# A change to a kernel

A Trainium2 kernel in Tile. Each change is traced through the code before it is run; then its result is given, and at the end why.

## The inputs

From the reference program:

~~~python
D_MODEL = 2048
BATCH = 1
SEQ = 256
DEPTH = 1
CHUNK = 64
N_BRANCH = 4
W_BRANCH = 1024
NORM_EPS = 1e-6
CONV_WIDTH = 3
RWKV_HEAD = 64
RWKV_HEADS = W_BRANCH // RWKV_HEAD
DECAY_LORA = 64
AAA_LORA = 64
RWKV_LN_EPS = 64e-5
FOX_HEAD = 64
FOX_HEADS = W_BRANCH // FOX_HEAD
Q_BLOCK = 128
POOL_WINDOWS = (2, 4, 8, 16)
POOL_GROUPS = len(POOL_WINDOWS)
POOL_GROUP_W = W_BRANCH // POOL_GROUPS
SHIFT_W = 3 * W_BRANCH + DECAY_LORA + AAA_LORA
IN_SIZES = (
    4 * W_BRANCH,
    SHIFT_W, W_BRANCH,
    3 * W_BRANCH, FOX_HEADS, W_BRANCH,
    W_BRANCH, W_BRANCH,
    N_BRANCH * D_MODEL,
)
N_IN = sum(IN_SIZES)
kernel_name = 'hybrid_gated_stream_encoder'
_first_inputs = setup_inputs
_narrow_inputs = setup_inputs
~~~

The reference program's inputs, by name, type and shape:

~~~text
x: float32 [1, 256, 2048]
norm_g: float32 [1, 2048]
w_in: float32 [1, 2048, 22672]
b_merge: float32 [1, 4, 2048]
conv_w: float32 [1, 3, 1024]
rwkv_mu: float32 [1, 3200]
rwkv_w0: float32 [1, 1024]
rwkv_w2: float32 [1, 64, 1024]
rwkv_a0: float32 [1, 1024]
rwkv_a2: float32 [1, 64, 1024]
rwkv_kk: float32 [1, 1024]
rwkv_ka: float32 [1, 1024]
rwkv_rk: float32 [1, 16, 64]
rwkv_ln_g: float32 [1, 1024]
rwkv_ln_b: float32 [1, 1024]
fox_bf: float32 [1, 16]
pool_w: float32 [1, 4, 256, 256]
pool_scale: float32 [1, 1024]
w_branch: float32 [1, 4, 1024, 2048]
w_out: float32 [1, 2048, 2048]
final_g: float32 [2048]
~~~

## The kernel

This version passes the check below.

~~~python
from contextlib import ExitStack
import numpy as np
import concourse.bass as bass
import concourse.tile as tile
from concourse import mybir
from concourse._compat import with_exitstack
F32 = mybir.dt.float32
F32R = mybir.dt.float32r
I32 = mybir.dt.int32
AF = mybir.ActivationFunctionType
ALU = mybir.AluOpType
AX = mybir.AxisListType
PSUM = bass.MemoryType.PSUM
P = 128
T = 256
NB = 2
D = 2048
W = 1024
CH = 512
HALF = 512
KG = 2
H = 64
NH = 8
NPAIR = 4
NORM_EPS = 1e-6
LN_EPS = 64e-5
POOL_WINDOWS = (2, 4, 8, 16)
DECAY = float(np.exp(-0.5))
NEG = -1e30
O_A = 0
O_B = 4096
O_LORA = O_B + 3072
O_BG = 7296
O_C = 8320
O_CF = 11392
O_CG = 11408
O_D = 12432
O_DG = 13456
O_M = 14480
_CONST_COLS = [
    ("ident", 128),
    ("cmat", 128),
    ("tri", 128),
    ("ones", 128),
    ("sel", 2),
    ("rmask", 256),
    ("cmask", 384),
    ("eye32", 256),
]
_COFF = {}
_n = 0
for _name, _w in _CONST_COLS:
    _COFF[_name] = (_n, _n + _w)
    _n += _w
N_CONST = _n
def make_constants():
    i = np.arange(P)[:, None]
    t = np.arange(P)[None, :]
    c = {}
    c["ident"] = (i == t)
    c["cmat"] = (i <= t).astype(np.float32) - (i <= P // 2 - 1)
    c["tri"] = (i <= t)
    c["ones"] = np.ones((P, P))
    c["sel"] = np.concatenate([(i >= P // 2), (i < P // 2)], axis=1)
    c["rmask"] = np.concatenate([(i < t), (i <= t)], axis=1)
    caus = np.where(i >= t, 0.0, NEG)
    c["cmask"] = np.concatenate([caus, np.zeros((P, P)), caus], axis=1)
    slot = np.arange(P) % 32
    rep = slot // NH
    ii = np.arange(32)[None, :, None]
    cc = np.arange(8)[None, None, :]
    c["eye32"] = (ii == rep[:, None, None] * 8 + cc).reshape(P, 256)
    consts = np.concatenate([np.asarray(c[n], np.float32).reshape(P, w) for n, w in _CONST_COLS], axis=1)
    s = np.arange(T)[:, None]
    t = np.arange(T)[None, :]
    bands = []
    for win in POOL_WINDOWS:
        band = ((s <= t) & (s > t - win)).astype(np.float32) / np.minimum(t + 1, win) - (s == t)
        bands.append(band[:P])
        bands.append(band[P:, P:])
    bands = np.concatenate(bands, axis=1).astype(np.float32)
    return np.ascontiguousarray(consts), np.ascontiguousarray(bands)
@with_exitstack
def kernel_body(
    ctx: ExitStack,
    tc: tile.TileContext,
    x: bass.AP,
    norm_g: bass.AP,
    w_in: bass.AP,
    b_merge: bass.AP,
    conv_w: bass.AP,
    rwkv_mu: bass.AP,
    rwkv_w0: bass.AP,
    rwkv_w2: bass.AP,
    rwkv_a0: bass.AP,
    rwkv_a2: bass.AP,
    rwkv_kk: bass.AP,
    rwkv_ka: bass.AP,
    rwkv_rk: bass.AP,
    rwkv_ln_g: bass.AP,
    rwkv_ln_b: bass.AP,
    fox_bf: bass.AP,
    pool_w: bass.AP,
    pool_scale: bass.AP,
    w_branch: bass.AP,
    w_out: bass.AP,
    final_g: bass.AP,
    consts: bass.AP,
    bands: bass.AP,
    out: bass.AP,
):
    nc = tc.nc
    v = nc.vector
    sc = nc.scalar
    gp = nc.gpsimd
    x_v = x[0].rearrange("(b p) d -> p b d", p=P)
    out_v = out[0].rearrange("(b p) d -> p b d", p=P)
    w_in_v = w_in[0].rearrange("(k p) n -> p k n", p=P)
    w_out_v = w_out[0].rearrange("(k p) n -> p k n", p=P)
    w_br_v = [w_branch[0, n].rearrange("(k p) n -> p k n", p=P) for n in range(4)]
    pers = ctx.enter_context(tc.tile_pool(name="pers", bufs=1))
    wpool = ctx.enter_context(tc.tile_pool(name="wpool", bufs=1))
    bc_pool = ctx.enter_context(tc.tile_pool(name="bc", bufs=3))
    ynat = ctx.enter_context(tc.tile_pool(name="ynat", bufs=1))
    wk = ctx.enter_context(tc.tile_pool(name="wk", bufs=1))
    ps_main = ctx.enter_context(tc.tile_pool(name="ps_main", bufs=3, space=PSUM))
    ps_ex = ctx.enter_context(tc.tile_pool(name="ps_ex", bufs=2, space=PSUM))
    def psum_ex(tag, shape=(P, 512)):
        return ps_ex.tile(list(shape), F32, name="ps_" + tag, tag=tag, bufs=1 if tag == "z" else 2)
    cst = pers.tile([P, N_CONST], F32, name="cst")
    sc.dma_start(out=cst, in_=consts)
    def K(name):
        lo, hi = _COFF[name]
        return cst[:, lo:hi]
    ident = K("ident")
    def bcast(src, n=CH):
        t = bc_pool.tile([P, n], F32, name="bcrow", tag="bcrow")
        gp.dma_start(out=t, in_=src.unsqueeze(0).to_broadcast([P, n]))
        return t
    def mid(t):
        return t.unsqueeze(1).to_broadcast([P, NB, t.shape[-1]])
    def flat(t):
        return t.rearrange("p a b -> p (a b)")
    xh = pers.tile([P, D // P, T], F32R, name="xh")
    xl = pers.tile([P, D // P, T], F32R, name="xl")
    rstd = pers.tile([P, NB], F32, name="rstd")
    rstd8 = pers.tile([P, NB], F32, name="rstd8")
    ngT = pers.tile([P, D // P], F32, name="ngT")
    ones1 = pers.tile([P, 1], F32, name="ones1")
    gp.memset(ones1, 1.0)
    rw_stack = ExitStack()
    xin = rw_stack.enter_context(tc.tile_pool(name="xin", bufs=1))
    ss = xin.tile([P, NB, 4], F32, name="ss")
    ssum = xin.tile([P, NB], F32, name="ssum")
    ng16 = xin.tile([16, P], F32, name="ng16")
    sc.dma_start(out=ng16, in_=norm_g[0].rearrange("(k p) -> k p", p=P))
    for q in range(4):
        xt = xin.tile([P, NB, CH], F32, name=f"x{q}")
        nc.sync.dma_start(out=xt, in_=x_v[:, :, q * CH:(q + 1) * CH])
        if q == 0:
            tp = psum_ex("c")
            nc.tensor.transpose(tp[:, 0:16], ng16, ident[:16, :16])
            v.tensor_copy(out=ngT, in_=tp[:, 0:16])
        for k2 in range(2):
            tp = psum_ex("c" if k2 else "r")
            for j in range(2):
                for b in range(NB):
                    c0 = (2 * k2 + j) * P
                    nc.tensor.transpose(tp[:, j * T + b * P:j * T + (b + 1) * P], xt[:, b, c0:c0 + P], ident)
            for j in range(2):
                k = q * 4 + k2 * 2 + j
                s = tp[:, j * T:(j + 1) * T]
                sc.activation(out=xh[:, k, :], in_=s, func=AF.Copy, scale=ngT[:, k:k + 1])
                v.scalar_tensor_tensor(out=xl[:, k, :], in0=s, scalar=ngT[:, k:k + 1],
                                       in1=xh[:, k, :].bitcast(F32), op0=ALU.mult, op1=ALU.subtract)
        for b in range(NB):
            sq = xin.tile([P, CH], F32, name="sq", bufs=2)
            sc.activation(out=sq, in_=xt[:, b, :], func=AF.Square, accum_out=ss[:, b, q:q + 1])
    v.tensor_reduce(out=ssum, in_=ss, axis=AX.X, op=ALU.add)
    v.tensor_scalar(out=ssum, in0=ssum, scalar1=1.0 / D, scalar2=NORM_EPS, op0=ALU.mult, op1=ALU.add)
    sc.activation(out=ssum, in_=ssum, func=AF.Sqrt)
    v.reciprocal(out=rstd, in_=ssum)
    v.tensor_scalar(out=rstd8, in0=rstd, scalar1=float(H) ** -0.5, scalar2=None, op0=ALU.mult)
    def products(ps, sth, stl, wh, wl, k0, nk, n):
        for b in range(NB):
            cols = slice(b * P, (b + 1) * P)
            o = ps[b][:, :n]
            for j in range(KG):
                k = k0 + j
                h, l = wh[:, j, :n], wl[:, j, :n]
                nc.tensor.matmul(o, lhsT=sth[:, k, cols], rhs=h, start=k == 0, stop=False)
                nc.tensor.matmul(o, lhsT=sth[:, k, cols], rhs=l, start=False, stop=False)
                nc.tensor.matmul(o, lhsT=stl[:, k, cols], rhs=h, start=False, stop=k == nk - 1)
    def new_ps():
        return [ps_main.tile([P, CH], F32, name="psm", tag="psm") for b in range(NB)]
    def chunk(ranges, nk, sth, stl):
        ps = new_ps()
        n = sum(r[2] for r in ranges)
        for g in range(nk // KG):
            with tc.high_priority():
                raw = wpool.tile([P, KG, CH], F32, name="raw", bufs=4)
                at = 0
                for wv, c0, w in ranges:
                    nc.sync.dma_start(out=raw[:, :, at:at + w], in_=wv[:, g * KG:(g + 1) * KG, c0:c0 + w])
                    at += w
                wh = wpool.tile([P, KG, CH], F32R, name="wh", bufs=3)
                wl = wpool.tile([P, KG, CH], F32R, name="wl", bufs=3)
                sc.activation(out=wh[:, :, :n], in_=raw[:, :, :n], func=AF.Copy)
                v.tensor_tensor(out=wl[:, :, :n], in0=raw[:, :, :n], in1=wh[:, :, :n].bitcast(F32),
                                op=ALU.subtract)
            products(ps, sth, stl, wh, wl, g * KG, nk, n)
        return ps
    def chunk_in(c0, n=CH):
        return chunk([(w_in_v, c0, n)], D // P, xh, xl)
    def evac(dst, ps, scale=rstd):
        for b in range(NB):
            sc.activation(out=dst[:, b, :], in_=ps[b], func=AF.Copy, scale=scale[:, b:b + 1])
    def silu_psum(dst, ps):
        for b in range(NB):
            sg = wk.tile([P, CH], F32, name="sg", bufs=2)
            sc.activation(out=sg, in_=ps[b], func=AF.Sigmoid, scale=rstd[:, b:b + 1])
            v.scalar_tensor_tensor(out=dst[:, b, :], in0=ps[b], scalar=rstd[:, b:b + 1], in1=sg,
                                   op0=ALU.mult, op1=ALU.mult)
    def shift(dst, src, n):
        gp.memset(dst[0:n, 0, :], 0.0)
        gp.dma_start(out=dst[n:112 + n], in_=src[0:112])
        gp.dma_start(out=dst[112 + n:P], in_=src[112:P - n])
        gp.dma_start(out=dst[0:n, 1, :], in_=src[P - n:P, 0, :])
    rw_stack.close()
    yb = ynat.tile([P, NB, W], F32, name="yb")
    yc = ynat.tile([P, NB, W], F32, name="yc")
    rw = rw_stack.enter_context(tc.tile_pool(name="rw", bufs=1))
    wa = rw.tile([P, W], F32, name="wa")
    gp.dma_start(out=wa[0:64, :], in_=rwkv_w2[0])
    gp.dma_start(out=wa[64:128, :], in_=rwkv_a2[0])
    GB = rw.tile([P, NH, 256], F32, name="GB")
    GK = [rw.tile([P, 256], F32, name=f"GK{i}") for i in range(2)]
    UF = rw.tile([P, NH, P], F32, name="UF")
    XC = rw.tile([P, NH, 64], F32, name="XC")
    T1 = rw.tile([P, NH, 64], F32, name="T1")
    SB = rw.tile([P, NPAIR, P], F32, name="SB")
    for t in (GB, GK[0], GK[1], UF, XC, T1, SB):
        gp.memset(t, 0.0)
    rmask = K("rmask").bitcast(I32)
    def heads(t):
        return t.rearrange("p b (h d) -> p (b h) d", d=H)
    def hbc(t):
        return t.unsqueeze(2).to_broadcast([P, t.shape[1], H])
    def rwkv_prep(hf, u):
        c = slice(hf * HALF, (hf + 1) * HALF)
        for i, t in enumerate(u):
            pv = rw.tile([P, NB, HALF], F32, name="pv", tag="pv")
            shift(pv, t, 1)
            mu = bcast(rwkv_mu[0, i * W + hf * HALF:i * W + (hf + 1) * HALF])
            v.tensor_tensor(out=pv, in0=pv, in1=t, op=ALU.subtract)
            v.tensor_tensor(out=pv, in0=pv, in1=mid(mu), op=ALU.mult)
            v.tensor_tensor(out=t, in0=t, in1=pv, op=ALU.add)
        r, k, _ = u
        s = rw.tile([P, NB, HALF], F32, name="s", tag="s")
        a = rw.tile([P, NB, HALF], F32, name="a", tag="a")
        for dst, rows, base in ((s, slice(0, 64), rwkv_w0), (a, slice(64, 128), rwkv_a0)):
            b0 = bcast(base[0, c])
            for b in range(NB):
                lps = psum_ex("r")
                nc.tensor.matmul(lps, lhsT=loraT[rows, b * P:(b + 1) * P], rhs=wa[rows, c], start=True, stop=True)
                v.tensor_tensor(out=dst[:, b, :], in0=lps, in1=b0, op=ALU.add)
            sc.activation(out=flat(dst), in_=flat(dst), func=AF.Sigmoid)
        kk = rw.tile([P, NB, HALF], F32, name="kk", tag="kk")
        kkb = bcast(rwkv_kk[0, c])
        v.tensor_tensor(out=kk, in0=k, in1=mid(kkb), op=ALU.mult)
        tmp = rw.tile([P, NB, HALF], F32, name="pv", tag="pv")
        v.tensor_tensor(out=tmp, in0=kk, in1=kk, op=ALU.mult)
        n2 = rw.tile([P, NB * NH], F32, name="n2")
        v.tensor_reduce(out=n2, in_=heads(tmp), axis=AX.X, op=ALU.add)
        v.tensor_scalar(out=n2, in0=n2, scalar1=1e-24, scalar2=None, op0=ALU.max)
        sc.activation(out=n2, in_=n2, func=AF.Sqrt)
        v.reciprocal(out=n2, in_=n2)
        v.tensor_tensor(out=heads(kk), in0=heads(kk), in1=hbc(n2), op=ALU.mult)
        kab = bcast(rwkv_ka[0, c])
        v.scalar_tensor_tensor(out=tmp, in0=a, scalar=-1.0, in1=mid(kab), op0=ALU.add, op1=ALU.mult)
        v.scalar_tensor_tensor(out=k, in0=tmp, scalar=1.0, in1=k, op0=ALU.add, op1=ALU.mult)
        v.tensor_tensor(out=a, in0=a, in1=kk, op=ALU.mult)
        rkb = bcast(rwkv_rk[0].rearrange("h d -> (h d)")[c])
        tmp = rw.tile([P, NB, HALF], F32, name="pv", tag="pv")
        v.tensor_tensor(out=tmp, in0=r, in1=k, op=ALU.mult)
        v.tensor_tensor(out=tmp, in0=tmp, in1=mid(rkb), op=ALU.mult)
        bon = rw.tile([P, NB * NH], F32, name="bon")
        v.tensor_reduce(out=bon, in_=heads(tmp), axis=AX.X, op=ALU.add)
        fps = psum_ex("r")
        fs = rw.tile([P, NPAIR], F32, name="fs")
        for p in range(NPAIR):
            for b in range(NB):
                nc.tensor.matmul(fps[:, p:p + 1], lhsT=s[:, b, p * P:(p + 1) * P], rhs=K("sel")[:, b:b + 1],
                                 start=(b == 0), stop=(b == NB - 1))
        sc.activation(out=fs, in_=fps[:, 0:NPAIR], func=AF.Exp, scale=-DECAY)
        return s, a, kk, bon, fs
    def rwkv_block(hf, b, u, prep):
        r, k, vv = (t[:, b, :] for t in u)
        s, a, kk = (t[:, b, :] for t in prep[:3])
        bon, fs = prep[3:]
        c = slice(hf * HALF, (hf + 1) * HALF)
        lps = psum_ex("r")
        nc.tensor.matmul(lps, lhsT=K("cmat"), rhs=s, start=True, stop=True)
        e1 = rw.tile([P, HALF], F32, name="e1")
        e2 = rw.tile([P, HALF], F32, name="e2")
        e0 = rw.tile([P, HALF], F32, name="e0")
        v.tensor_tensor(out=e0, in0=lps, in1=s, op=ALU.subtract)
        sc.activation(out=e1, in_=lps, func=AF.Exp, scale=-DECAY)
        sc.activation(out=e2, in_=lps, func=AF.Exp, scale=DECAY)
        sc.activation(out=e0, in_=e0, func=AF.Exp, scale=-DECAY)
        v.tensor_tensor(out=kk, in0=kk, in1=e0, op=ALU.mult)
        v.tensor_tensor(out=r, in0=r, in1=e1, op=ALU.mult)
        v.scalar_tensor_tensor(out=a, in0=a, scalar=-1.0, in1=e2, op0=ALU.mult, op1=ALU.mult)
        v.tensor_tensor(out=k, in0=k, in1=e2, op=ALU.mult)
        GT = rw.tile([P, NPAIR, 512], F32, name="GT")
        for p in range(NPAIR):
            tp = psum_ex("r")
            for j, t in enumerate((kk, r, a, k)):
                nc.tensor.transpose(tp[:, j * P:(j + 1) * P], t[:, p * P:(p + 1) * P], ident)
            sc.activation(out=GT[:, p, :], in_=tp, func=AF.Copy)
        ZY = rw.tile([P, 2, NH, H], F32, name="ZY")
        for h2 in range(0, NH, 4):
            zy = psum_ex("z")
            for h in range(h2, h2 + 4):
                p, r0 = h // 2, (h % 2) * H
                rows = slice(r0, r0 + H)
                gps = psum_ex("r")
                nc.tensor.matmul(gps[:, 0:256], lhsT=GT[rows, p, 256:384], rhs=GT[rows, p, 0:256],
                                 start=True, stop=True)
                nc.tensor.matmul(gps[:, 256:512], lhsT=GT[rows, p, 384:512], rhs=GT[rows, p, 0:256],
                                 start=True, stop=True)
                v.copy_predicated(out=GB[:, h, :], mask=rmask, data=gps[:, 0:256])
                gk = GK[h % 2]
                v.copy_predicated(out=gk, mask=rmask, data=gps[:, 256:512])
                vh = vv[:, h * H:(h + 1) * H]
                j = (h - h2) * H
                nc.tensor.matmul(zy[:, j:j + H], lhsT=gk[:, 0:P], rhs=vh, start=True, stop=True)
                nc.tensor.matmul(zy[:, 256 + j:256 + j + H], lhsT=gk[:, P:2 * P], rhs=vh, start=True, stop=True)
            sc.activation(out=ZY[:, :, h2:h2 + 4, :],
                          in_=zy.rearrange("p (a h d) -> p a h d", a=2, d=H), func=AF.Copy)
        MT = rw.tile([P, 32, 32], F32, name="MT")
        for q in range(4):
            qs = slice(32 * q, 32 * q + 32)
            src = GB[qs, :, 32 * q:32 * q + 32].rearrange("p u t -> p t u")
            src = src.unsqueeze(2).to_broadcast([32, 32, 4, NH])
            v.transpose(out=MT[qs].rearrange("p t (r u) -> p t r u", u=NH), in_=src)
        gp.memset(MT.rearrange("p a b -> p (a b)")[:, 0:1024:33], 1.0)
        UQ = rw.tile([P, 32, 8], F32, name="UQ")
        gp.tensor_copy(out=flat(UQ), in_=K("eye32"))
        for i in range(30, -1, -1):
            n = 32 - i
            tm = rw.tile([P, 8, 32], F32, name="tm", bufs=2)
            v.tensor_tensor(out=tm[:, :, 0:n], in0=UQ[:, i:32, :].rearrange("p j c -> p c j"),
                            in1=MT[:, i:32, i].unsqueeze(1).to_broadcast([P, 8, n]), op=ALU.mult)
            v.tensor_reduce(out=UQ[:, i, :], in_=tm[:, :, 0:n], axis=AX.X, op=ALU.add)
        for q in range(4):
            qs = slice(32 * q, 32 * q + 32)
            dst = UF[qs, :, 32 * q:32 * q + 32].rearrange("p u (r c) -> p c r u", c=8)
            v.transpose(out=dst, in_=UQ[qs].rearrange("p i c -> p c i"))
        for q in (0, 2):
            qs = slice(32 * q, 32 * q + 32)
            v.transpose(out=XC[qs, :, 16 * q:16 * q + 32], in_=UF[qs, :, 32 * q:32 * q + 32])
        tps = psum_ex("r")
        for h in range(NH):
            nc.tensor.matmul(tps[:, h * 64:(h + 1) * 64], lhsT=GB[:, h, 0:P], rhs=XC[:, h, :], start=True, stop=True)
        tv = tps.rearrange("p (h d) -> p h d", d=64)
        v.tensor_copy(out=T1[32:64, :, 0:32], in_=tv[32:64, :, 0:32])
        v.tensor_copy(out=T1[96:128, :, 32:64], in_=tv[96:128, :, 32:64])
        tps = psum_ex("r")
        for h in range(NH):
            uodd = UF[:, h, :].rearrange("p (a b) -> p a b", b=64)[:, :, 32:64]
            nc.tensor.matmul(tps[0:64, h * 64:(h + 1) * 64], lhsT=T1[:, h, :], rhs=uodd, start=True, stop=True)
        tv = tps.rearrange("p (h d) -> p h d", d=64)
        v.tensor_copy(out=UF[0:32, :, 32:64], in_=tv[0:32, :, 0:32])
        v.tensor_copy(out=UF[64:96, :, 96:128], in_=tv[32:64, :, 32:64])
        z = ZY[:, 0].rearrange("p h d -> p (h d)")
        y = ZY[:, 1].rearrange("p h d -> p (h d)")
        if b > 0:
            for j, dst in ((0, z), (1, y)):
                sps = psum_ex("r")
                for p in range(NPAIR):
                    nc.tensor.matmul(sps[:, p * P:(p + 1) * P], lhsT=GT[:, p, j * P:(j + 1) * P],
                                     rhs=SB[:, p, :], start=True, stop=True)
                v.tensor_tensor(out=dst, in0=sps, in1=dst, op=ALU.add)
        ub = rw.tile([P, HALF], F32, name="e2")
        tb = rw.tile([P, HALF], F32, name="e0")
        ups = psum_ex("r")
        for h in range(NH):
            hs = slice(h * H, (h + 1) * H)
            nc.tensor.matmul(ups[:, hs], lhsT=UF[:, h, :], rhs=z[:, hs], start=True, stop=True)
        sc.activation(out=ub, in_=ups, func=AF.Copy)
        ups = psum_ex("r")
        for h in range(NH):
            hs = slice(h * H, (h + 1) * H)
            nc.tensor.matmul(ups[0:64, hs], lhsT=GB[0:64, h, 64:128], rhs=ub[0:64, hs], start=True, stop=True)
        v.tensor_copy(out=tb[64:128, :], in_=ups[0:64, :])
        ups = psum_ex("r")
        for h in range(NH):
            hs = slice(h * H, (h + 1) * H)
            nc.tensor.matmul(ups[64:128, hs], lhsT=UF[64:128, h, 64:128], rhs=tb[64:128, hs], start=True, stop=True)
        v.tensor_tensor(out=ub[64:128, :], in0=ups[64:128, :], in1=ub[64:128, :], op=ALU.add)
        if b == 0:
            sps = psum_ex("r")
            for p in range(NPAIR):
                pc = slice(p * P, (p + 1) * P)
                nc.tensor.matmul(sps[:, pc], lhsT=a[:, pc], rhs=ub[:, pc], start=True, stop=False)
                nc.tensor.matmul(sps[:, pc], lhsT=k[:, pc], rhs=vv[:, pc], start=False, stop=True)
            sv = sps.rearrange("p (a d) -> p a d", d=P)
            for j in range(2):
                rs = slice(64 * j, 64 * j + 64)
                v.tensor_tensor(out=SB[rs, :, rs], in0=sv[rs, :, rs],
                                in1=fs[rs].unsqueeze(2).to_broadcast([64, NPAIR, 64]), op=ALU.mult)
        ups = psum_ex("r")
        for h in range(NH):
            hs = slice(h * H, (h + 1) * H)
            nc.tensor.matmul(ups[:, hs], lhsT=GB[:, h, P:2 * P], rhs=ub[:, hs], start=True, stop=True)
        v.tensor_tensor(out=y, in0=ups, in1=y, op=ALU.add)
        y3 = ZY[:, 1]
        st = rw.tile([P, NH], F32, name="st")
        var = rw.tile([P, NH], F32, name="var")
        t = rw.tile([P, HALF], F32, name="e1")
        t3 = t.rearrange("p (h d) -> p h d", d=H)
        v.tensor_reduce(out=st, in_=y3, axis=AX.X, op=ALU.add)
        v.tensor_scalar(out=st, in0=st, scalar1=1.0 / H, scalar2=None, op0=ALU.mult)
        v.tensor_tensor(out=y3, in0=y3, in1=hbc(st), op=ALU.subtract)
        v.tensor_tensor(out=t, in0=y, in1=y, op=ALU.mult)
        v.tensor_reduce(out=var, in_=t3, axis=AX.X, op=ALU.add)
        v.tensor_scalar(out=var, in0=var, scalar1=1.0 / H, scalar2=LN_EPS, op0=ALU.mult, op1=ALU.add)
        sc.activation(out=var, in_=var, func=AF.Sqrt)
        v.reciprocal(out=var, in_=var)
        v.tensor_tensor(out=y3, in0=y3, in1=hbc(var), op=ALU.mult)
        lg = bcast(rwkv_ln_g[0, c])
        v.tensor_tensor(out=y, in0=y, in1=lg, op=ALU.mult)
        lb = bcast(rwkv_ln_b[0, c])
        v.tensor_tensor(out=y, in0=y, in1=lb, op=ALU.add)
        v.tensor_tensor(out=t3, in0=vv.rearrange("p (h d) -> p h d", d=H),
                        in1=hbc(bon[:, b * NH:(b + 1) * NH]), op=ALU.mult)
        v.tensor_tensor(out=y, in0=y, in1=t, op=ALU.add)
        v.tensor_tensor(out=yb[:, b, c], in0=yb[:, b, c], in1=y, op=ALU.mult)
    cq = pers.tile([P, NB, 16], F32, name="cq")
    loraT = pers.tile([P, T], F32, name="loraT")
    def lora_and_forget(lu, cf):
        lp = wk.tile([P, NB, P], F32, name="qk", bufs=2)
        shift(lp, lu, 1)
        mub = bcast(rwkv_mu[0, 3072:3200], 128)
        v.tensor_tensor(out=lp, in0=lp, in1=lu, op=ALU.subtract)
        v.tensor_tensor(out=lp, in0=lp, in1=mid(mub), op=ALU.mult)
        v.tensor_tensor(out=lu, in0=lu, in1=lp, op=ALU.add)
        sc.activation(out=lu[:, :, 0:64], in_=lu[:, :, 0:64], func=AF.Tanh)
        tp = psum_ex("r")
        for b in range(NB):
            nc.tensor.transpose(tp[:, b * P:(b + 1) * P], lu[:, b, :], ident)
        v.tensor_copy(out=loraT, in_=tp[:, 0:T])
        bfb = bcast(fox_bf[0], 16)
        v.tensor_tensor(out=cf, in0=cf, in1=mid(bfb), op=ALU.add)
        fa = wk.tile([P, NB, 16], F32, name="fa")
        sc.activation(out=fa, in_=cf, func=AF.Abs)
        sc.activation(out=fa, in_=fa, func=AF.Exp, scale=-1.0)
        sc.activation(out=fa, in_=fa, func=AF.Ln, bias=ones1)
        v.tensor_scalar(out=cf, in0=cf, scalar1=0.0, scalar2=None, op0=ALU.min)
        v.tensor_tensor(out=cf, in0=cf, in1=fa, op=ALU.subtract)
        tp = psum_ex("c")
        nc.tensor.matmul(tp[:, 0:16], lhsT=K("tri"), rhs=cf[:, 0, :], start=True, stop=True)
        v.tensor_copy(out=cq[:, 0, :], in_=tp[:, 0:16])
        tp = psum_ex("c")
        nc.tensor.matmul(tp[:, 0:16], lhsT=K("tri"), rhs=cf[:, 1, :], start=True, stop=False)
        nc.tensor.matmul(tp[:, 0:16], lhsT=K("ones"), rhs=cf[:, 0, :], start=False, stop=True)
        v.tensor_copy(out=cq[:, 1, :], in_=tp[:, 0:16])
    def fox_inputs(hf):
        c0 = O_C + hf * HALF
        qk = []
        for j, (nm, scl) in enumerate((("qa", rstd8), ("ka", rstd))):
            t = wk.tile([P, NB, NH, H + 2], F32, name=nm)
            ps = chunk_in(c0 + j * W)
            for b in range(NB):
                sc.activation(out=t[:, b, :, 0:H], in_=ps[b].rearrange("p (h d) -> p h d", d=H),
                              func=AF.Copy, scale=scl[:, b:b + 1])
            one, cc = (H + 1, H) if j == 0 else (H, H + 1)
            gp.memset(t[:, :, :, one], 1.0)
            v.tensor_scalar(out=t[:, :, :, cc], in0=cq[:, :, hf * NH:(hf + 1) * NH],
                            scalar1=1.0 if j == 0 else -1.0, scalar2=None, op0=ALU.mult)
            qk.append(t)
        vt = wk.tile([P, NB, HALF], F32, name="va")
        evac(vt, chunk_in(c0 + 2 * W))
        silu_psum(yc[:, :, hf * HALF:(hf + 1) * HALF], chunk_in(O_CG + hf * HALF))
        return qk[0], qk[1], vt
    def fox_head(hf, h, qa, ka, vt):
        R = H + 2
        tp = psum_ex("c")
        for j, t in enumerate((qa, ka)):
            for b in range(NB):
                nc.tensor.transpose(tp[0:R, j * T + b * P:j * T + (b + 1) * P], t[:, b, h, :], ident)
        qk = wk.tile([R, 2 * T], F32, name="qk", bufs=2)
        sc.activation(out=qk, in_=tp[0:R, :], func=AF.Copy)
        lg = psum_ex("c")
        nc.tensor.matmul(lg[:, 0:P], lhsT=qk[:, 0:P], rhs=qk[:, T:T + P], start=True, stop=True)
        nc.tensor.matmul(lg[:, P:3 * P], lhsT=qk[:, P:2 * P], rhs=qk[:, T:2 * T], start=True, stop=True)
        pt = wk.tile([P, 3 * P], F32, name="pt", bufs=2)
        v.tensor_tensor(out=pt, in0=lg[:, 0:3 * P], in1=K("cmask"), op=ALU.add)
        mx = wk.tile([P, NB], F32, name="mx", bufs=2)
        sm = wk.tile([P, NB], F32, name="sm", bufs=2)
        for b, s in ((0, slice(0, P)), (1, slice(P, 3 * P))):
            v.tensor_reduce(out=mx[:, b:b + 1], in_=pt[:, s], axis=AX.X, op=ALU.max, negate=True)
            sc.activation(out=pt[:, s], in_=pt[:, s], func=AF.Exp, bias=mx[:, b:b + 1], accum_out=sm[:, b:b + 1])
        v.reciprocal(out=sm, in_=sm)
        tp = psum_ex("c")
        for j in range(3):
            nc.tensor.transpose(tp[:, j * P:(j + 1) * P], pt[:, j * P:(j + 1) * P], ident)
        pT = wk.tile([P, 3 * P], F32, name="pT", bufs=2)
        sc.activation(out=pT, in_=tp[:, 0:3 * P], func=AF.Copy)
        op = psum_ex("c")
        hs = slice(h * H, (h + 1) * H)
        nc.tensor.matmul(op[:, 0:H], lhsT=pT[:, 0:P], rhs=vt[:, 0, hs], start=True, stop=True)
        nc.tensor.matmul(op[:, H:2 * H], lhsT=pT[:, P:2 * P], rhs=vt[:, 0, hs], start=True, stop=False)
        nc.tensor.matmul(op[:, H:2 * H], lhsT=pT[:, 2 * P:3 * P], rhs=vt[:, 1, hs], start=False, stop=True)
        for b in range(NB):
            dst = yc[:, b, hf * HALF + h * H:hf * HALF + (h + 1) * H]
            v.scalar_tensor_tensor(out=dst, in0=op[:, b * H:(b + 1) * H], scalar=sm[:, b:b + 1], in1=dst,
                                   op0=ALU.mult, op1=ALU.mult)
    def b_inputs(hf):
        t = [rw.tile([P, NB, HALF], F32, name="u" + nm) for nm in "rkv"]
        c0 = O_B + hf * HALF
        for j in range(3):
            if j == 2 and hf == 1:
                n0 = 328
                ps = chunk_in(c0 + 2 * W, n0)
                for b in range(NB):
                    sc.activation(out=t[2][:, b, 0:n0], in_=ps[b][:, 0:n0], func=AF.Copy, scale=rstd[:, b:b + 1])
                n1 = HALF - n0
                lu = wk.tile([P, NB, P], F32, name="qk", bufs=2)
                cf = wk.tile([P, NB, 16], F32, name="cf")
                ps = chunk([(w_in_v, c0 + 2 * W + n0, n1 + P), (w_in_v, O_CF, 16)], D // P, xh, xl)
                for b in range(NB):
                    for dst, lo, hi in ((t[2][:, b, n0:HALF], 0, n1), (lu[:, b, :], n1, n1 + P),
                                        (cf[:, b, :], n1 + P, n1 + P + 16)):
                        sc.activation(out=dst, in_=ps[b][:, lo:hi], func=AF.Copy, scale=rstd[:, b:b + 1])
                lora_and_forget(lu, cf)
            else:
                evac(t[j], chunk_in(c0 + j * W))
        return t
    u = b_inputs(1)
    prep = rwkv_prep(1, u)
    for hf in range(2):
        silu_psum(yb[:, :, hf * HALF:(hf + 1) * HALF], chunk_in(O_BG + hf * HALF))
    rwkv_block(1, 0, u, prep)
    fox = fox_inputs(0)
    rwkv_block(1, 1, u, prep)
    for h in range(NH):
        fox_head(0, h, *fox)
    u = b_inputs(0)
    prep = rwkv_prep(0, u)
    fox = fox_inputs(1)
    rwkv_block(0, 0, u, prep)
    for h in range(NH):
        fox_head(1, h, *fox)
    rwkv_block(0, 1, u, prep)
    rw_stack.close()
    ytp = ctx.enter_context(tc.tile_pool(name="ytp", bufs=1))
    yT = {}
    def split_T(dst, k0, src, nk):
        for k2 in range(0, nk, 2):
            tp = psum_ex("r" if (k2 // 2) % 2 else "z")
            for j in range(2):
                for b in range(NB):
                    nc.tensor.transpose(tp[:, j * T + b * P:j * T + (b + 1) * P],
                                        src[:, b, (k2 + j) * P:(k2 + j + 1) * P], ident)
            hi = flat(dst[0][:, k0 + k2:k0 + k2 + 2, :])
            sc.activation(out=hi, in_=tp, func=AF.Copy)
            v.tensor_tensor(out=flat(dst[1][:, k0 + k2:k0 + k2 + 2, :]), in0=tp, in1=hi.bitcast(F32),
                            op=ALU.subtract)
    def new_yT(nm):
        yT[nm] = [ytp.tile([P, W // P, T], F32R, name=f"y{nm}{i}") for i in "hl"]
        return yT[nm]
    yTa = new_yT("a")
    for hf in range(2):
        c = slice(hf * HALF, (hf + 1) * HALF)
        cg = wk.tile([P, NB, HALF], F32, name="qa")
        evac(cg, chunk_in(O_A + W + hf * HALF))
        pz = wk.tile([P, NB, HALF], F32, name="ka")
        ps = chunk_in(O_A + 2 * W + hf * HALF)
        for b in range(NB):
            v.scalar_tensor_tensor(out=pz[:, b, :], in0=ps[b], scalar=rstd[:, b:b + 1], in1=cg[:, b, :],
                                   op0=ALU.mult, op1=ALU.mult)
        z = wk.tile([P, NB, HALF], F32, name="va")
        cw = bcast(conv_w[0, 2, c])
        v.tensor_tensor(out=z, in0=pz, in1=mid(cw), op=ALU.mult)
        for n in (1, 2):
            p1 = wk.tile([P, NB, HALF], F32, name="qa")
            shift(p1, pz, n)
            cw = bcast(conv_w[0, 2 - n, c])
            v.tensor_tensor(out=p1, in0=p1, in1=mid(cw), op=ALU.mult)
            v.tensor_tensor(out=z, in0=z, in1=p1, op=ALU.add)
        ps = chunk_in(O_A + hf * HALF)
        for b in range(NB):
            v.scalar_tensor_tensor(out=z[:, b, :], in0=ps[b], scalar=rstd[:, b:b + 1], in1=z[:, b, :],
                                   op0=ALU.mult, op1=ALU.mult)
        g = wk.tile([P, NB, HALF], F32, name="ka")
        silu_psum(g, chunk_in(O_A + 3 * W + hf * HALF))
        v.tensor_tensor(out=z, in0=z, in1=g, op=ALU.mult)
        split_T(yTa, hf * 4, z, 4)
    split_T(new_yT("b"), 0, yb, 8)
    split_T(new_yT("c"), 0, yc, 8)
    yTd = new_yT("d")
    for hf in range(2):
        ud = wk.tile([P, NB, HALF], F32, name="qa")
        evac(ud, chunk_in(O_D + hf * HALF))
        yd = wk.tile([P, NB, HALF], F32, name="va")
        psb = bcast(pool_scale[0, hf * HALF:(hf + 1) * HALF])
        for g2 in range(2):
            g = hf * 2 + g2
            band = wk.tile([P, 384], F32, name="pt", bufs=2)
            gp.dma_start(out=band, in_=bands[:, g * 384:(g + 1) * 384])
            pw = wk.tile([P, 2, T], F32, name="qk", bufs=2)
            gp.dma_start(out=pw, in_=pool_w[0, g].rearrange("(k p) n -> p k n", p=P))
            pT = wk.tile([P, 2, T], F32, name="sg", bufs=2)
            for j in range(2):
                cs = slice((g2 * 2 + j) * P, (g2 * 2 + j + 1) * P)
                tp = psum_ex("c")
                nc.tensor.matmul(tp[:, 0:T], lhsT=ud[:, 0, cs], rhs=band[:, 0:T], start=True, stop=False)
                nc.tensor.matmul(tp[:, P:T], lhsT=ud[:, 1, cs], rhs=band[:, T:T + P], start=False, stop=True)
                v.tensor_copy(out=pT[:, j, :], in_=tp[:, 0:T])
            tp = psum_ex("c")
            for b in range(NB):
                for j in range(2):
                    nc.tensor.matmul(tp[:, b * T:(b + 1) * T], lhsT=pT[:, j, b * P:(b + 1) * P], rhs=pw[:, j, :],
                                     start=(j == 0), stop=(j == 1))
            gs = slice(g2 * T, (g2 + 1) * T)
            for b in range(NB):
                v.tensor_tensor(out=yd[:, b, gs], in0=tp[:, b * T:(b + 1) * T], in1=psb[:, gs], op=ALU.mult)
        g = wk.tile([P, NB, HALF], F32, name="ka")
        silu_psum(g, chunk_in(O_DG + hf * HALF))
        v.tensor_tensor(out=yd, in0=yd, in1=g, op=ALU.mult)
        split_T(yTd, hf * 4, yd, 4)
    mh = [ynat.tile([P, 8, T], F32R, name=n) for n in ("yb", "yc")]
    ml = [ytp.tile([P, 8, T], F32R, name=n) for n in ("ml0", "ml1")]
    for dc in range(4):
        mg = wk.tile([P, NB, CH], F32, name="va")
        for n, nm in enumerate("abcd"):
            gt = wk.tile([P, NB, CH], F32, name="qa")
            bm = bcast(b_merge[0, n, dc * CH:(dc + 1) * CH])
            ps = chunk_in(O_M + n * D + dc * CH)
            for b in range(NB):
                v.scalar_tensor_tensor(out=gt[:, b, :], in0=ps[b], scalar=rstd[:, b:b + 1], in1=bm,
                                       op0=ALU.mult, op1=ALU.add)
            sc.activation(out=flat(gt), in_=flat(gt), func=AF.Sigmoid)
            ps = chunk([(w_br_v[n], dc * CH, CH)], W // P, *yT[nm])
            for b in range(NB):
                if n == 0:
                    v.tensor_tensor(out=mg[:, b, :], in0=ps[b], in1=gt[:, b, :], op=ALU.mult)
                else:
                    v.tensor_tensor(out=gt[:, b, :], in0=ps[b], in1=gt[:, b, :], op=ALU.mult)
                    v.tensor_tensor(out=mg[:, b, :], in0=mg[:, b, :], in1=gt[:, b, :], op=ALU.add)
        split_T([mh[dc // 2], ml[dc // 2]], (dc % 2) * 4, mg, 4)
    class Parts:
        def __init__(self, parts):
            self.parts = parts
        def __getitem__(self, key):
            _, k, cols = key
            return self.parts[k // 8][:, k % 8, cols]
    yo = [ytp.tile([P, NB, 1024], F32, name=n) for n in ("yah", "ybh")]
    xr = [ytp.tile([P, NB, 1024], F32, name=n) for n in ("yal", "ybl")]
    for j in range(2):
        gp.dma_start(out=xr[j], in_=x_v[:, :, j * 1024:(j + 1) * 1024])
    fss = pers.tile([P, NB, 4], F32, name="fss")
    frs = pers.tile([P, NB], F32, name="frs")
    for dc in range(4):
        fg = bcast(final_g[dc * CH:(dc + 1) * CH])
        ps = chunk([(w_out_v, dc * CH, CH)], D // P, Parts(mh), Parts(ml))
        cs = slice((dc % 2) * CH, (dc % 2 + 1) * CH)
        for b in range(NB):
            y = yo[dc // 2][:, b, cs]
            v.tensor_tensor(out=y, in0=ps[b], in1=xr[dc // 2][:, b, cs], op=ALU.add)
            sq = wk.tile([P, CH], F32, name="sg", bufs=2)
            sc.activation(out=sq, in_=y, func=AF.Square, accum_out=fss[:, b, dc:dc + 1])
            v.tensor_tensor(out=y, in0=y, in1=fg, op=ALU.mult)
    v.tensor_reduce(out=frs, in_=fss, axis=AX.X, op=ALU.add)
    v.tensor_scalar(out=frs, in0=frs, scalar1=1.0 / D, scalar2=NORM_EPS, op0=ALU.mult, op1=ALU.add)
    sc.activation(out=frs, in_=frs, func=AF.Sqrt)
    v.reciprocal(out=frs, in_=frs)
    for j in range(2):
        for b in range(NB):
            if b:
                v.tensor_scalar(out=yo[j][:, b, :], in0=yo[j][:, b, :], scalar1=frs[:, b:b + 1], scalar2=None,
                                op0=ALU.mult)
            else:
                sc.activation(out=yo[j][:, b, :], in_=yo[j][:, b, :], func=AF.Copy, scale=frs[:, b:b + 1])
        nc.sync.dma_start(out=out_v[:, :, j * 1024:(j + 1) * 1024], in_=yo[j])
_INS = ['x', 'norm_g', 'w_in', 'b_merge', 'conv_w', 'rwkv_mu', 'rwkv_w0', 'rwkv_w2', 'rwkv_a0', 'rwkv_a2',
        'rwkv_kk', 'rwkv_ka', 'rwkv_rk', 'rwkv_ln_g', 'rwkv_ln_b', 'fox_bf', 'pool_w', 'pool_scale',
        'w_branch', 'w_out', 'final_g']
_OUTS = [((1, 256, 2048), 'float32')]
def kernel(**inputs):
    import numpy as _np
    import concourse.bacc as _bacc
    import concourse.tile as _tile
    from concourse import mybir as _mybir
    from concourse.bass_utils import run_bass_kernel_spmd as _run
    nc = _bacc.Bacc("TRN2", target_bir_lowering=False, num_devices=1)
    arrays, args = {}, []
    consts, bands = make_constants()
    named = [(n, _np.ascontiguousarray(inputs[n])) for n in _INS] + [("consts", consts), ("bands", bands)]
    for name, a in named:
        arrays[f"in_{name}_dram"] = a
        args.append(nc.dram_tensor(f"in_{name}_dram", a.shape, _mybir.dt.from_np(a.dtype), kind="ExternalInput").ap())
    for i, (shape, dtype) in enumerate(_OUTS):
        dt = _mybir.dt.from_np(_np.dtype(dtype))
        args.append(nc.dram_tensor(f"out_{i}_dram", shape, dt, kind="ExternalOutput").ap())
    with _tile.TileContext(nc) as tc:
        kernel_body(tc, *args)
    r = _run(nc, [arrays], core_ids=[0])
    return r.results[0]["out_0_dram"]
~~~

## The check

Each version is built for the chip and then run in the instruction-level simulator with its race detector on. The run must end, and the outputs must be finite and agree with the reference within bounds. A version can fail by a data race, a semaphore race, a deadlock, NaN or inf, wrong values, a read of memory that it has not written, or a refusal by the build. The simulator fills memory that was never written with NaN and refuses most reads of bytes that still belong to an earlier tile. Tile gives a tile its slot at its first write; tiles of one tag take their slots in the order in which the code first writes them, while other ready work may be reordered; a deadlock over slots is found when the kernel is built.

## Change 1, to the kernel above

~~~diff
--- before.py
+++ after.py
@@ -1,4 +1,4 @@
-from contextlib import ExitStack
+from contextlib import ExitStack, contextmanager
 import numpy as np
 import concourse.bass as bass
 import concourse.tile as tile
@@ -127,6 +127,14 @@
     ps_ex = ctx.enter_context(tc.tile_pool(name="ps_ex", bufs=2, space=PSUM))
     def psum_ex(tag, shape=(P, 512)):
         return ps_ex.tile(list(shape), F32, name="ps_" + tag, tag=tag, bufs=1 if tag == "z" else 2)
+    RWKV, FOX, REST = 1000, 20000, 40000
+    at = {RWKV: RWKV, FOX: FOX}
+    tc.cur_priority = REST
+    @contextmanager
+    def level(n):
+        own, tc.cur_priority = tc.cur_priority, at[n]
+        yield
+        at[n], tc.cur_priority = tc.cur_priority, own
     cst = pers.tile([P, N_CONST], F32, name="cst")
     sc.dma_start(out=cst, in_=consts)
     def K(name):
@@ -538,22 +546,22 @@
             else:
                 evac(t[j], chunk_in(c0 + j * W))
         return t
+    def rwkv(hf, u):
+        with level(RWKV):
+            prep = rwkv_prep(hf, u)
+            for b in range(NB):
+                rwkv_block(hf, b, u, prep)
+    def fox(hf, qkv):
+        with level(FOX):
+            for h in range(NH):
+                fox_head(hf, h, *qkv)
     u = b_inputs(1)
-    prep = rwkv_prep(1, u)
     for hf in range(2):
         silu_psum(yb[:, :, hf * HALF:(hf + 1) * HALF], chunk_in(O_BG + hf * HALF))
-    rwkv_block(1, 0, u, prep)
-    fox = fox_inputs(0)
-    rwkv_block(1, 1, u, prep)
-    for h in range(NH):
-        fox_head(0, h, *fox)
-    u = b_inputs(0)
-    prep = rwkv_prep(0, u)
-    fox = fox_inputs(1)
-    rwkv_block(0, 0, u, prep)
-    for h in range(NH):
-        fox_head(1, h, *fox)
-    rwkv_block(0, 1, u, prep)
+    rwkv(1, u)
+    fox(0, fox_inputs(0))
+    rwkv(0, b_inputs(0))
+    fox(1, fox_inputs(1))
     rw_stack.close()
     ytp = ctx.enter_context(tc.tile_pool(name="ytp", bufs=1))
     yT = {}
~~~

### Trace

1. The diff, hunk by hunk.
- Import: `contextmanager` is added.
- After `psum_ex`: constants `RWKV, FOX, REST = 1000, 20000, 40000`, a dictionary `at`, an assignment `tc.cur_priority = REST`, and a context manager `level(n)`. No buffer, bank or shape is touched.
- Driver: new functions `rwkv(hf, u)` and `fox(hf, qkv)`. The trace order of `rwkv_prep`, `rwkv_block`, `fox_inputs` and `fox_head` changes. Tags concerned, among others: `u*`, `s`, `a`, `kk`, `pv`, `e0..e2`, `GT`, `ZY`, `MT`, `UQ`, `qa`, `ka`, `va`, `qk`, `pt`, `bcrow`, PSUM `r`, `z`, `c`, `psm`.

2. Python names. `chunk` holds `at = 0` and `at += w`. Does this overwrite the dictionary? Those assignments are local to `chunk`, which has no `nonlocal`, so `level` still sees the outer `at`. The old variable `fox` is gone; the new `def fox` is never rebound, and no later line reads `prep`, `u` or the old tuple. `fox_inputs` returns `qk[0], qk[1], vt`, and `*qkv` supplies `qa, ka, vt`.

3. `level`, run by hand. Entry to the first `rwkv`: `own` takes the REST counter (40000 plus what was traced), and `cur_priority` becomes 1000. On exit `at[1000]` keeps the advanced counter and `cur_priority` goes back to `own`. The second entry continues from the saved value. The key `n` remains 1000 or 20000, so the lookup holds. One rwkv half traces on the order of a thousand instructions, two halves a few thousand, well under 20000; even an overlap of bands would alter only preference.

4. Interaction with `tc.high_priority()`. Its body is not printed. It is used only in `chunk`. In `fox(0, fox_inputs(0))` and `rwkv(0, b_inputs(0))` Python evaluates the argument first, so every `chunk` runs outside `level`. The two contexts never nest.

5. New trace order: `b_inputs(1)`, gates into `yb` for both halves, prep 1, blocks (1,0) and (1,1), `fox_inputs(0)`, heads 0, `b_inputs(0)`, prep 0, blocks (0,0) and (0,1), `fox_inputs(1)`, heads 1.
- `u*` (one slot each): written by `b_inputs(1)`, last read in block (1,1), rewritten by `b_inputs(0)` later.
- `s`, `a`, `kk`, `bon`: prep 0 follows the last read by block (1,1); `fs` is last read by block (1,0), earlier still.
- `loraT` and `cq` are written in `b_inputs(1)` by `lora_and_forget`, before prep 1 and before `fox_inputs(0)`.
- `yb[:, b, c]` is multiplied in a block: `silu_psum(yb...)` for both halves is traced first.

6. State carried between blocks. Block (1,0) writes `SB`; (1,1) reads it under `if b > 0`; (0,0) rewrites it; (0,1) reads it. The block order (1,0),(1,1),(0,0),(0,1) is that of the old driver, so `GB`, `GK`, `UF`, `XC`, `T1` see the same sequence, and their zeroed parts remain zero.

7. FOX buffers. `qa`, `ka`, `va` have one slot. `fox_inputs(0)` writes, heads 0 read all eight times, then `fox_inputs(1)` writes again. The conv section's `qa` tile `cg` comes after heads 1. Heads multiply `yc`, whose half is written at the end of the corresponding `fox_inputs`. No head is traced before its inputs.

8. Can priority 1000 let a later instruction run ahead of a producer? Prep 0 now outranks everything at REST, but its `shift(pv, t, 1)` reads `t` written by the evacuation of `b_inputs(0)`. Tile records read, write and overwrite dependencies at trace time, and priority selects only among ready instructions. The same holds for `yb` gates and for the `u*` overwrite against the readers of block (1,1).

9. Slot deadlock. Question: can high-priority work hold a slot that lower-priority earlier work needs? Take `bcrow`, three slots: mu rows of prep 0, `lg` and `lb` of each block, `cw` of the conv section. First writes are made in code order, so the conv rows cannot take a slot before `lb` of block (0,1). Generally, look at the earliest unissued instruction in code: every earlier accessor is issued, and no later tile of its tag has a slot. It is stuck only if the straight code order itself keeps too many tiles live.

10. That count per tag, in the moved code.
- `r` (two): `gps` is consumed by two `copy_predicated` per head before the next; `tps`, `ups`, `sps` are each evacuated before the one after next. At most two are live.
- `z` (one): `zy` for `h2=0` is copied into `ZY` before `h2=4` writes; the last copy precedes `split_T`.
- `c` (two): in a head `tp`, `lg`, `tp`, `op` are each consumed in turn.
- `psm` (three): two per chunk, evacuated before the following chunk's second tile is needed.
- `qk` (two): `lu` and `lp` end in `lora_and_forget`; heads use one each.
- `e0`/`e2` are reused as `tb`/`ub` after the last reads of the exponentials in the block.
- `pv`: `tmp` for the norm is finished at the `k` update, before the bonus `tmp`.
The serial order is therefore feasible.

11. Pools. `rw_stack.close()` still follows all RWKV work in trace order, both blocks of half 0 included, and heads 1, which use no `rw` tile. `ytp` tiles reuse that area; their first writes, at REST, depend on the release of `rw`. The first `rw_stack.close()` for `xin` is before any `level`.

12. PSUM banks: 3 + 2 + 2 + 1 = 8, unchanged. More RWKV, FOX and chunk matmuls may interleave on TensorE. Would a `start` clear another open group? The Trainium skill's PSUM page says a first matmul clears bits over its own 2 KiB bank in the quadrants it writes. Open groups of chunk, RWKV and FOX lie in distinct banks. Within `fps`, column p finishes before column p+1 starts, and the same tile dependencies order same-bank accesses of two engines.

13. Operands and arithmetic: no instruction is added or altered. The halves use disjoint columns of `yb` and `yc`, so results remain those of the earlier version.

14. Weighing. Nothing found leads to a failure. The riskiest access is prep 0's read of `u*` at priority 1000 while their writers are at REST; the evacuations traced in `b_inputs(0)` before `with level(RWKV)` close it by dependency. The residue is the unprinted handling of `cur_priority`. The forecast is a pass.

Verdict before the run: it passes the check (chance of passing: 88 in 100).

### Result

The version passed the check.

## Why change 1 passed

A near version read memory that it had not written, or went out of bounds:

~~~text
RuntimeError: Attempt to read data for sbuf tensor yb_197 (id: 28) accessed memory that's uninitialized
~~~

From that version to this one:

~~~diff
--- before.py
+++ after.py
@@ -1,3 +1,3 @@
-from contextlib import ExitStack
+from contextlib import ExitStack, contextmanager
 import numpy as np
 import concourse.bass as bass
@@ -128,4 +128,12 @@
     def psum_ex(tag, shape=(P, 512)):
         return ps_ex.tile(list(shape), F32, name="ps_" + tag, tag=tag, bufs=1 if tag == "z" else 2)
+    RWKV, FOX, REST = 1000, 20000, 40000
+    at = {RWKV: RWKV, FOX: FOX}
+    tc.cur_priority = REST
+    @contextmanager
+    def level(n):
+        own, tc.cur_priority = tc.cur_priority, at[n]
+        yield
+        at[n], tc.cur_priority = tc.cur_priority, own
     cst = pers.tile([P, N_CONST], F32, name="cst")
     sc.dma_start(out=cst, in_=consts)
@@ -539,20 +547,20 @@
                 evac(t[j], chunk_in(c0 + j * W))
         return t
+    def rwkv(hf, u):
+        with level(RWKV):
+            prep = rwkv_prep(hf, u)
+            for b in range(NB):
+                rwkv_block(hf, b, u, prep)
+    def fox(hf, qkv):
+        with level(FOX):
+            for h in range(NH):
+                fox_head(hf, h, *qkv)
     u = b_inputs(1)
-    prep = rwkv_prep(1, u)
-    for b in range(NB):
-        rwkv_block(1, b, u, prep)
-    fox = fox_inputs(0)
-    for h in range(NH):
-        fox_head(0, h, *fox)
     for hf in range(2):
         silu_psum(yb[:, :, hf * HALF:(hf + 1) * HALF], chunk_in(O_BG + hf * HALF))
-    u = b_inputs(0)
-    prep = rwkv_prep(0, u)
-    for b in range(NB):
-        rwkv_block(0, b, u, prep)
-    fox = fox_inputs(1)
-    for h in range(NH):
-        fox_head(1, h, *fox)
+    rwkv(1, u)
+    fox(0, fox_inputs(0))
+    rwkv(0, b_inputs(0))
+    fox(1, fox_inputs(1))
     rw_stack.close()
     ytp = ctx.enter_context(tc.tile_pool(name="ytp", bufs=1))
~~~

The place to break is the last line of `rwkv_block`: `v.tensor_tensor(out=yb[:, b, c], in0=yb[:, b, c], in1=y, op=ALU.mult)`. It reads `yb`, so the gate must already be in the tile. The only earlier writer is the loop `silu_psum(yb[:, :, hf * HALF:(hf + 1) * HALF], chunk_in(O_BG + hf * HALF))`.

In this version that loop is traced for both halves before `rwkv(1, u)`, so the multiply depends on the gate writes.

The near version traced `rwkv_block(1, b, u, prep)` for both blocks ahead of the loop. The multiply then read columns 512 to 1023 with no writer before it, and the message names the tensor, `yb_197`. The message names no instruction, but the multiply is the only line that reads `yb` ahead of that loop. The later gate write would also have overwritten the product.

The new `level(RWKV)` gives the blocks the low number 1000 against 40000 for the gates. That does not undo the order: dependencies are recorded as the code is traced, and priority orders only ready work. This rule comes from the way Tile works, and the run agrees with it. The version before the change also had the loop ahead of `rwkv_block(1, 0, u, prep)`. The priority lines over the near version's order were not run.

On a chip. No chip run of this version is shown, and a pass in the simulator leaves that open.

The trace in hindsight. The forecast was right. Step 5 decided it ("`silu_psum(yb...)` for both halves is traced first"), with step 8 for priority.

Step 2 is false in "no later line reads `prep`, `u` or the old tuple": `rwkv(1, u)` reads `u`, bound by `u = b_inputs(1)`.

Step 3 is false in "two halves a few thousand": a block traces about 240 instructions and a prep about 60, so two halves give roughly 1,100. The bound of 20000 holds all the more.

Steps 3, 4 and 14 rest on the unprinted handling of `cur_priority` and `high_priority`. The pass settles that doubt and the slot doubt of step 9 for this build.

To carry over. When a change regroups calls or adds scheduling priorities, find each in-place update such as `yb = yb * y` and check that its first writer is still traced before it; priority does not supply a missing writer.
